# A change to a kernel

A Trainium2 kernel in Tile. Each change is traced through the code before it is run; then its result is given, and at the end why.

## The inputs

From the reference program:

~~~python
D_MODEL = 1024
BATCH = 1
SEQ = 1024
DEPTH = 2
HEAD_DIM = 64
ROT_DIM = HEAD_DIM // 4
ROPE_THETA = 500000.0
BLOCK = 128
NORM_EPS = 1e-6
RWKV_HEADS = 6
RWKV_WIDTH = RWKV_HEADS * HEAD_DIM
DECAY_RANK = 64
ICL_RANK = 64
GN_EPS = 64e-5
DECAY_SCALE = math.exp(-0.5)
DSA_HEADS = 4
DSA_WIDTH = DSA_HEADS * HEAD_DIM
IDX_HEADS = 8
IDX_DIM = 32
IDX_ROT_DIM = IDX_DIM // 4
DSA_TOPK = 256
DIL_WINDOWS = (128, 512, 2048)
DIL_RATES = (1, 4, 16)
DIL_GROUPS = 3
DIL_HEADS_PER_GROUP = 2
DIL_HEADS = DIL_GROUPS * DIL_HEADS_PER_GROUP
DIL_WIDTH = DIL_HEADS * HEAD_DIM
MIX_WIDTH = RWKV_WIDTH + DSA_WIDTH + DIL_WIDTH
PLE_DIM = 256
RWKV_COLS = (RWKV_WIDTH, RWKV_WIDTH, RWKV_WIDTH, RWKV_WIDTH, DECAY_RANK, ICL_RANK)
RWKV_IN_WIDTH = 4 * RWKV_WIDTH + DECAY_RANK + ICL_RANK
DSA_COLS = (DSA_WIDTH, HEAD_DIM, HEAD_DIM, IDX_HEADS * IDX_DIM, IDX_DIM, IDX_HEADS, DSA_WIDTH)
DSA_IN_WIDTH = 2 * DSA_WIDTH + 2 * HEAD_DIM + IDX_HEADS * IDX_DIM + IDX_DIM + IDX_HEADS
def setup_inputs(seed: int = 0) -> dict:
    key = jax.random.key(seed)
    ks = jax.random.split(key, 20)
    f32 = jnp.float32
    nrm = lambda kk, shape, scale: scale * jax.random.normal(kk, shape, f32)
    L = DEPTH
    return {
        'x': nrm(ks[0], (BATCH, SEQ, D_MODEL), 1.0),
        'p': nrm(ks[1], (DEPTH, BATCH, SEQ, PLE_DIM), 1.0),
        'norm_g': 1.0 + nrm(ks[2], (L, D_MODEL), 0.05),
        'w_in': nrm(ks[3], (L, D_MODEL, IN_COLS), D_MODEL ** -0.5),
        'tshift_mu': jax.random.uniform(ks[4], (L, RWKV_IN_WIDTH), f32),
        'rwkv_w0': jax.random.uniform(ks[5], (L, RWKV_WIDTH), f32, -6.0, 1.0),
        'rwkv_w_up': nrm(ks[6], (L, DECAY_RANK, RWKV_WIDTH), DECAY_RANK ** -0.5),
        'rwkv_a0': nrm(ks[7], (L, RWKV_WIDTH), 0.5),
        'rwkv_a_up': nrm(ks[8], (L, ICL_RANK, RWKV_WIDTH), ICL_RANK ** -0.5),
        'rwkv_k_k': 0.85 + nrm(ks[9], (L, RWKV_WIDTH), 0.05),
        'rwkv_k_a': 1.0 + nrm(ks[10], (L, RWKV_WIDTH), 0.05),
        'rwkv_r_k': nrm(ks[11], (L, RWKV_HEADS, HEAD_DIM), 0.1),
        'rwkv_ln_g': 1.0 + nrm(ks[12], (L, RWKV_WIDTH), 0.05),
        'rwkv_ln_b': nrm(ks[13], (L, RWKV_WIDTH), 0.01),
        'w_out': nrm(ks[14], (L, MIX_WIDTH, D_MODEL), 0.5 * MIX_WIDTH ** -0.5),
        'ple_norm_g': 1.0 + nrm(ks[15], (L, D_MODEL), 0.05),
        'ple_w_gate': nrm(ks[16], (L, D_MODEL, D_MODEL), D_MODEL ** -0.5),
        'ple_w_proj': nrm(ks[17], (L, PLE_DIM, D_MODEL), 0.5 * PLE_DIM ** -0.5),
        'final_norm_g': 1.0 + nrm(ks[18], (D_MODEL,), 0.05),
    }
def setup_inputs(seed=0):
    import zlib
    import numpy as np
    out = dict(_drawn_inputs(seed))
    spreads = {}
    factors = {'rwkv_w_up': 5.729,
     'rwkv_k_k': 18.848,
     'rwkv_k_a': 5.14,
     'rwkv_ln_g': 5.996,
     'rwkv_ln_b': 28.68,
     'ple_norm_g': 7.76}
    for name, (base, spread) in spreads.items():
        noise = np.random.default_rng([zlib.crc32(name.encode()), seed]).standard_normal(out[name].shape)
        drawn = base * np.exp(spread * noise) if base else spread * noise
        out[name] = __import__('jax').numpy.asarray(drawn.astype(out[name].dtype))
    for name, factor in factors.items():
        out[name] = (out[name] * factor).astype(out[name].dtype)
    return out
~~~

## The kernel

This version passes the check below. Parts that the changes do not touch are left out, as marked.

~~~python
import math
from contextlib import ExitStack, contextmanager
import numpy as np
import concourse.bass as bass
import concourse.tile as tile
from concourse import mybir
from concourse._compat import with_exitstack
F32 = mybir.dt.float32
F32R = mybir.dt.float32r
BF = mybir.dt.bfloat16
I32 = mybir.dt.int32
AF = mybir.ActivationFunctionType
OP = mybir.AluOpType
AX = mybir.AxisListType
PSUM = bass.MemoryType.PSUM
DRAM = bass.MemoryType.DRAM
SEQ = 1024
D = 1024
DEPTH = 2
NT = SEQ // 128
RATES = (1, 4, 8)
THETA = 500000.0
GN_EPS = 64e-5
# ... lines 24 to 29 stand in the diff
    j = np.arange(SEQ)
    return (j % n) * rate + j // n
def _const_layout():
    parts = []
    def add(name, arr):
        a = np.zeros((128, arr.shape[1]), np.float32)
        a[:arr.shape[0]] = arr
        parts.append((name, a))
    p = np.arange(128)
    add("ident", np.eye(128))
    def rope(order, half):
        inv = (THETA ** (-np.arange(half) / half)).astype(np.float32)
        ang = order.astype(np.float32)[:, None] * inv[None]
        c, s = np.cos(ang.astype(np.float64)), np.sin(ang.astype(np.float64))
        lay = lambda t: t.reshape(NT, 128, 2 * half).transpose(1, 0, 2).reshape(128, -1)
        return lay(np.concatenate([c, c], 1)), lay(np.concatenate([-s, s], 1))
    for g, r in enumerate(RATES):
# ... lines 47 to 49 left out
    c, s = rope(np.arange(SEQ), 4)
    add("ic", c)
    add("is", s)
    k = np.arange(128)
    own = k[None] <= p[:, None]
    add("m_prev", np.where(k[None] >= p[:, None], 0, NEG))
    add("m_own", np.where(own, 0, NEG))
    add("m_two", np.where(own & (k[None] % 2 == p[:, None] % 2), 0, NEG))
    add("m_idx", np.where(own, 0, FLOOR))
    s, t = (p % 64)[:, None], np.arange(64)[None]
    add("gmask", np.concatenate([s < t, s <= t], 1))
    add("bones", (p[:, None] // 64 == np.arange(2)[None]))
# ... lines 62 to 68 stand in the diff
        off += a.shape[1]
    return lay, np.concatenate([a for _, a in parts], 1).astype(np.float32)
LAYOUT, CONSTS = _const_layout()
@with_exitstack
def tile_kernel(ctx, tc, x, p, norm_g, w_in, tshift_mu, rwkv_w0, rwkv_w_up, rwkv_a0, rwkv_a_up, rwkv_k_k,
                rwkv_k_a, rwkv_r_k, rwkv_ln_g, rwkv_ln_b, w_out, ple_norm_g, ple_w_gate, ple_w_proj,
                final_norm_g, consts, out, dbg=None, depth=DEPTH, stop=None):
    nc = tc.nc
# ... lines 77 to 84 stand in the diff
    SP.dma_start(cst, consts)
    def C(name):
        o, n = LAYOUT[name]
        return cst[:, o:o + n]
    ident = C("ident")
    mhalf = cp.tile([128, 1], F32, name="mhalf")
    POOL.memset(mhalf, -0.5)
    def bank(tag, bufs, shape=None, name=None):
        return ps.tile(shape or [128, 512], F32, tag=tag, bufs=bufs, name=name or tag)
# ... lines 94 to 111 stand in the diff
        ACT.copy(H, src)
        DVE.tensor_tensor(L, src, H.bitcast(F32), OP.subtract)
    def rstd_of(dst, ss, scale, eps):
        POOL.tensor_scalar(dst, ss, scale, eps, OP.mult, OP.add)
        POOL.tensor_tensor(dst, dst, mhalf.to_broadcast(list(dst.shape)), OP.pow)
    PRM = {}
    _n = 0
    for nm, cnt in (("mu", 13), ("w0", 3), ("a0", 3), ("kk", 3), ("ka", 3), ("rk", 3), ("lg", 3), ("lb", 3)):
        PRM[nm] = (_n, cnt)
        _n += cnt
    def params(i):
        rows = cp.tile([_n, 128], F32, name="prows")
        srcs = dict(mu=tshift_mu[i], w0=rwkv_w0[i], a0=rwkv_a0[i], kk=rwkv_k_k[i], ka=rwkv_k_a[i],
                    rk=rwkv_r_k[i].rearrange("h d -> (h d)"), lg=rwkv_ln_g[i], lb=rwkv_ln_b[i])
        for nm, (o, cnt) in PRM.items():
            SP.dma_start(rows[o:o + cnt], srcs[nm].rearrange("(a b) -> a b", b=128))
        t = pst()
        PE.transpose(t[:, :_n], rows, ident[:_n, :_n])
        prm = cp.tile([128, 64], F32, name="prm")
        DVE.tensor_copy(prm[:, :_n], t[:, :_n])
        col = {nm: prm[:, o:o + cnt] for nm, (o, cnt) in PRM.items()}
# ... lines 133 to 137 left out
        DVE.tensor_scalar(col["c1"], col["ka"], -0.5, 1.0, OP.mult, OP.add)
        for nm in ("w0", "a0", "kk", "ka"):
            DVE.tensor_scalar(col[nm], col[nm], 0.5, None, OP.mult)
        return col
    yT = dp.tile([D, SEQ], F32, name="yT")
# ... lines 143 to 145 left out
    zr = dp.tile([1664, SEQ], F32, name="zr")
# ... lines 147 to 149 left out
        junk = np_.tile([128, D], BF, name="th", bufs=1)
        ss = np_.tile([128, 2], F32, name="ss", bufs=4)
        ACT.activation(junk, xt, AF.Square, accum_out=ss[:, 0:1])
# ... lines 153 to 160 left out
    def wload(wp, W, cols, rows=D):
# ... lines 162 to 183 left out
    def rope(wk, z, cs, sn, half):
        h = z.shape[2]
        cs = cs.rearrange("p (t o r) -> p t o r", t=NT, o=1)
        sn = sn.rearrange("p (t o r) -> p t o r", t=NT, o=1)
        bc = [128, NT, h, half]
        tmp = wk.tile([128, NT * 4 * 16], F32, name="th")[:, :NT * h * 2 * half]
        tmp = tmp.rearrange("p (t h r) -> p t h r", t=NT, h=h)
# ... lines 191 to 229 left out
        z = dz.tile([128, NT, 256], F32, name="zt", bufs=2)
# ... lines 231 to 239 left out
        z = dz.tile([128, NT, 256], F32, name="zt", bufs=2)
# ... lines 241 to 258 left out
        for nm in ("qS", "kS", "ikS", "iq", "v", "iw"):
# ... lines 260 to 302 left out
                junk = da.tile([128, SEQ], BF, name="bias")
# ... lines 304 to 319 left out
    def dsa_mask(ds, da, d):
# ... lines 321 to 329 left out
        for qb in range(2, NT):
# ... lines 331 to 338 left out
            bias = da.tile([128, SEQ], BF, name="bias")
# ... lines 340 to 348 left out
    def silu2(pool, g):
        n = g.shape[2]
        for t in range(0, NT, 512 // n):
            gg = g[:, t:t + 512 // n]
            th = pool.tile([128, 512 // n, n], F32, name="th")
            ACT.activation(th, gg, AF.Tanh, scale=0.5)
            DVE.scalar_tensor_tensor(gg, th, 1.0, gg, OP.add, OP.mult)
    def dsa_attend(i, da, d):
        qS, kS, v = d["qS"], d["kS"], d["v"]
        for qb in range(NT):
            n = (qb + 1) * 128
            qc = slice(qb * 128, n)
            bias = da.tile([128, SEQ], BF, name="bias", bufs=2)[:, :n]
            SP.dma_start(bias, biasd[qb])
            sg = da.tile([128, 256], F32, name="sg", bufs=2)
            SP.dma_start(sg, sgd[qc])
            st = da.tile([128, 4, 4], F32, name="st", bufs=2)
            o = pso()
            for h in range(4):
                b = psa().rearrange("p a b -> p (a b)")
                for c0 in range(0, n, 512):
                    kc = slice(c0, min(n, c0 + 512))
                    PE.matmul(b[:, kc], qS[:, h, qc], kS[:, 0, kc], start=True, stop=False)
                    PE.matmul(b[:, kc], qS[:64, h, qc], kS[:64, 1, kc], start=False, stop=True)
                pr = da.tile([128, SEQ], F32, name="pr", bufs=2)
                DVE.tensor_tensor_reduce(pr[:, :n], b[:, :n], bias, 1.0, FLOOR, OP.add, OP.max,
                                         accum_out=st[:, 0, h:h + 1])
                POOL.tensor_scalar(st[:, 1, h:h + 1], st[:, 0, h:h + 1], -0.125, None, OP.mult)
                ACT.activation(pr[:, :n], pr[:, :n], AF.Exp, bias=st[:, 1, h:h + 1], scale=0.125,
                               accum_out=st[:, 2, h:h + 1])
                for k0 in range(0, qb + 1, 4):
                    m = min(4, qb + 1 - k0)
                    t = psta()
                    for k in range(m):
                        PE.transpose(t[:, k * 128:(k + 1) * 128], pr[:, (k0 + k) * 128:(k0 + k + 1) * 128], ident)
                    pT = da.tile([128, 512], F32, name="pT", bufs=2)
                    ACT.copy(pT[:, :m * 128], t[:, :m * 128])
                    for k in range(m):
                        PE.matmul(o[:, h * 64:(h + 1) * 64], pT[:, k * 128:(k + 1) * 128], v[:, k0 + k],
# ... lines 388 to 394 stand in the diff
            DVE.tensor_tensor(y, y, sg, OP.mult)
# ... lines 396 to 402 stand in the diff
    def residues(T, rate):
        names = "abcd"[:len(T.shape) - 1]
        lhs = " ".join(names)
        return T.rearrange(f"{lhs} (i r) -> {lhs} r i", r=rate)
    def group_order(rate):
# ... lines 408 to 419 left out
    def dil_group(i, gi, wp, dl, HT, LT, g):
# ... lines 421 to 439 left out
        g["O", gi] = O = dl.tile([128, NT, 128], F32, name=f"O{gi}")
        for tt in range(NT):
# ... lines 442 to 444 left out
            lo = 0 if prev else 128
            kc = slice(tt * 128 - 128 + lo, tt * 128 + 128)
            om, _ = LAYOUT["m_prev"]
            mask = cst[:, om + lo:om + 256] if gi < 2 else C("m_two")
            b = psa()
            pr = dl.tile([128, 2, 256], F32, name="d2", bufs=3)
            nm = dl.tile([128, 2], F32, name="nm", bufs=2)
# ... lines 452 to 475 left out
    def dil_join(dl, g):
# ... lines 477 to 484 left out
        tmp = dl.tile([128, NT, 2], F32, name="jt")
# ... lines 486 to 489 left out
        ACT.activation(e, e, AF.Exp, scale=0.125)
# ... lines 491 to 497 left out
        for gi in range(3):
# ... lines 499 to 505 left out
            O = g["O", gi].rearrange("p t (h e) -> p t h e", h=2)
# ... lines 507 to 510 left out
            for j in range(2):
# ... lines 512 to 516 left out
                else:
                    ACT.copy(yv[:, j * 512 // n:(j + 1) * 512 // n], t.rearrange("p (r i) -> p r i", i=n))
            SP.dma_start(yT[(5 + gi) * 128:(6 + gi) * 128], y)
    def rwkv_z(i, wp, rz, HT, LT, col):
        for f2 in range(0, 13, 2):
            m = min(2, 13 - f2)
            w = wload(wp, w_in[i], [(RW + f2 * 128, m * 128)])
            for e in range(m):
                f = f2 + e
                fc = slice(e * 128, e * 128 + 128)
                z = rz.tile([128, SEQ], F32, name="q4", bufs=3)
                last = rz.tile([128, 1], F32, name="last", bufs=2)
                mu, mu1 = col["mu"][:, f:f + 1], col["mu1"][:, f:f + 1]
                for j in range(2):
                    c = slice(j * 512, j * 512 + 512)
                    b = psz()
                    mm3(b, [((w[k][0][:, fc], w[k][1][:, fc]), (HT[:, k, c], LT[:, k, c])) for k in range(8)])
                    ACT.activation(z[:, c], b, AF.Copy, scale=mu1)
                    DVE.scalar_tensor_tensor(z[:, j * 512 + 1:j * 512 + 512], b[:, :511], mu,
                                             z[:, j * 512 + 1:j * 512 + 512], OP.mult, OP.add)
                    if j == 0:
                        DVE.tensor_scalar(last, b[:, 511:512], mu, None, OP.mult)
                    else:
# ... lines 540 to 718 stand in the diff
        hrow = lambda h: slice(h % 2 * 64, h % 2 * 64 + 64)
        hcol = lambda h: slice(h * 64, h * 64 + 64)
        for c in range(4):
            e, cp_ = c % 2, c // 2
            s0, s1 = S
            br = slice(64 - 64 * e, 128 - 64 * e)
            sp = rk.tile([128, 3, 64], F32, name="sp", bufs=2)
            for h in range(2):
                POOL.tensor_tensor(sp[hrow(h)], s0[hrow(h), :, hrow(h)],
                                   PC[hrow(h), :, c:c + 1].to_broadcast([64, 3, 64]), OP.mult)
            b = psz()
            for pr in range(3):
                for h in (2 * pr, 2 * pr + 1):
                    PE.matmul(b[br, hcol(h)], G[:, e, cp_, h, :64], SV[:, cp_, e, hcol(h)], start=True, stop=False)
                    PE.matmul(b[br, hcol(h)], AR[:, pr, c, :64], s0[:, pr, hrow(h)], start=False, stop=True)
            rs = rk.tile([128, 384], F32, name="rs", bufs=2)
            ACT.copy(rs[br], b[br, :384])
            b = psz()
# ... lines 737 to 750 stand in the diff
                PE.matmul(o, s0[:, h // 2, hrow(h)], AR[:, h // 2, c, 64:], start=False, stop=True)
            ACT.copy(Y[:, :, c * 64:c * 64 + 64], b[:, :192].rearrange("p (r t) -> p r t", r=3))
# ... lines 753 to 773 stand in the diff
            yt = tw.tile([128, 8, 128], F32, name="hn", bufs=2)
            SP.dma_start(yt, yT[:, tk].rearrange("(k p) t -> p k t", p=128))
            split(HT[:, :, tk], LT[:, :, tk], yt)
        xb = tw.tile([128, NT, D], F32, name="xb")
        for tt in range(NT):
            SP.dma_start(xb[:, tt], src[tt * 128:tt * 128 + 128])
        gb = tw.tile([128, D], F32, name="gb")
        SP.dma_start(gb, ple_norm_g[i:i + 1].to_broadcast([128, D]))
        pH = tw.tile([128, 2, SEQ], F32R, name="pH")
        pL = tw.tile([128, 2, SEQ], F32R, name="pL")
        for n in range(4):
            cc = slice(n * 256, n * 256 + 256)
            w = wload(wp, w_out[i], [(n * 256, 256)])
            for tp in range(0, NT, 2):
                b = psz()
# ... lines 789 to 793 left out
                if n == 2:
                    for tt in (tp, tp + 1):
# ... lines 796 to 800 left out
                        tk = slice(tt * 128, tt * 128 + 128)
                        split(pH[:, :, tk], pL[:, :, tk], t[:, :256].rearrange("p (k t) -> p k t", k=2))
                if n == 3:
                    for tt in (tp, tp + 1):
                        norm_tile(tw, xb[:, tt], gb, HT, LT, slice(tt * 128, tt * 128 + 128))
        for n in range(4):
            cc = slice(n * 256, n * 256 + 256)
            wq = wload(wp, ple_w_proj[i], [(n * 256, 256)], rows=256)
            w = wload(wp, ple_w_gate[i], [(n * 256, 256)])
            for tp in range(0, NT, 2):
# ... lines 811 to 814 left out
                b = psz()
# ... lines 816 to 818 left out
                th = tw.tile([128, 512], F32, name="tg", bufs=2)
                ACT.activation(th, b, AF.Tanh, scale=0.5)
                DVE.scalar_tensor_tensor(th, th, 1.0, bp, OP.add, OP.mult)
                xx = xb[:, tp:tp + 2, cc]
                DVE.scalar_tensor_tensor(xx, th.rearrange("p (e c) -> p e c", e=2), 0.5, xx, OP.mult, OP.add)
# ... lines 824 to 829 stand in the diff
            e = min(gens, key=lambda e: (e[2] + 0.5) / e[1])
            e[2] += 1
            try:
                next(e[0])
                yield
            except StopIteration:
                gens.remove(e)
    def seq(*gens):
        for g in gens:
            yield from g
    def trace(g):
        for _ in g:
# ... lines 842 to 856 stand in the diff
                if i == 0:
                    tiles = ((tt, None) for tt in range(NT))
                else:
                    tiles = tail(i - 1, HT, LT, tw, wp, x if i == 1 else xres)
                for tt, xt in tiles:
                    tk = slice(tt * 128, tt * 128 + 128)
                    if xt is None:
                        xt = tw.tile([128, D], F32, name="xt", bufs=4)
                        SP.dma_start(xt, x[tk])
                    elif i < depth:
                        SP.dma_start(xres[tk], xt)
                    if i < depth:
                        norm_tile(tw, xt, gb, HT, LT, tk)
                        continue
                    junk = tw.tile([128, D], BF, name="th", bufs=1)
                    ss = tw.tile([128, 2], F32, name="ss", bufs=4)
                    ACT.activation(junk, xt, AF.Square, accum_out=ss[:, 0:1])
                    rstd_of(ss[:, 1:2], ss[:, 0:1], 1.0 / D, 1e-6)
                    DVE.scalar_tensor_tensor(xt, xt, ss[:, 1:2], gb, OP.mult, OP.mult)
                    SP.dma_start(out[tk], xt)
            if i == depth:
                return
            with psum_phase(2):
                col = params(i)
# ... lines 881 to 891 stand in the diff
                SP.dma_start(sgd.rearrange("(t p) c -> p t c", p=128), sg)
                trace(merge((zs, 13 + 3 * 10), (seq(dsa_select(sp_, zp, d), dsa_mask(ds, zp, d)), 31 + 6)))
                dil_join(zp, g)
# ... lines 895 to 902 stand in the diff
            S = [rk.tile([128, 3, 128], F32, name=f"S{j}") for j in range(2)]
# ... lines 904 to 913 stand in the diff
            return
_INS = ["x", "p", "norm_g", "w_in", "tshift_mu", "rwkv_w0", "rwkv_w_up", "rwkv_a0", "rwkv_a_up", "rwkv_k_k",
        "rwkv_k_a", "rwkv_r_k", "rwkv_ln_g", "rwkv_ln_b", "w_out", "ple_norm_g", "ple_w_gate", "ple_w_proj",
        "final_norm_g"]
def kernel(**inputs):
    import concourse.bacc as bacc
    from concourse.bass_utils import run_bass_kernel_spmd
    nc = bacc.Bacc("TRN2", target_bir_lowering=False, num_devices=1)
    arrays, args = {}, []
    for name in _INS + ["consts"]:
        a = np.ascontiguousarray(CONSTS if name == "consts" else inputs[name])
        arrays[f"in_{name}_dram"] = a
        args.append(nc.dram_tensor(f"in_{name}_dram", a.shape, mybir.dt.from_np(a.dtype), kind="ExternalInput").ap())
    args.append(nc.dram_tensor("out_0_dram", (1, SEQ, D), F32, kind="ExternalOutput").ap())
    with tile.TileContext(nc) as tc:
        tile_kernel(tc, *args)
    r = run_bass_kernel_spmd(nc, [arrays], core_ids=[0])
    return r.results[0]["out_0_dram"]
~~~

## The check

Each version is built for the chip and then run in the instruction-level simulator with its race detector on. The run must end, and the outputs must be finite and agree with the reference within bounds. A version can fail by a data race, a semaphore race, a deadlock, NaN or inf, wrong values, a read of memory that it has not written, or a refusal by the build. The simulator fills memory that was never written with NaN and refuses most reads of bytes that still belong to an earlier tile. Tile gives a tile its slot at its first write; tiles of one tag take their slots in the order in which the code first writes them, while other ready work may be reordered; a deadlock over slots is found when the kernel is built.

## Change 1, to the kernel above

~~~diff
--- before.py
+++ after.py
@@ -24,6 +24,7 @@
 DECAY = math.exp(-0.5)
 NEG = -1e30
 FLOOR = -3e38
+SPLIT = 6
 RW, DS, DL = 0, 1664, 2600
 def _token_order(rate):
     n = SEQ // rate
@@ -62,7 +63,7 @@
     same = p[:, None] // 64 == k[None] // 64
     add("bsum", same)
     add("cmat", np.eye(128) - same / 64.0)
-    add("reset", np.repeat((np.arange(512) % 64 > 0)[None], 128, 0))
+    add("reset", np.repeat((np.arange(768) % 64 > 0)[None], 128, 0))
     off, lay = 0, {}
     for name, a in parts:
         lay[name] = (off, a.shape[1])
@@ -77,8 +78,8 @@
     PE, ACT, DVE, POOL, SP = nc.tensor, nc.scalar, nc.vector, nc.gpsimd, nc.sync
     dbg = dbg or (lambda name, ap: None)
     x, out = x[0], out[0]
-    cp = ctx.enter_context(tc.tile_pool(name="cp", bufs=1))
-    ps = ctx.enter_context(tc.tile_pool(name="ps", bufs=1, space=PSUM))
+    cp = ctx.enter_context(tc.tile_pool(name="cp", bufs=1, reuse_waits="tile"))
+    ps = ctx.enter_context(tc.tile_pool(name="ps", bufs=1, space=PSUM, reuse_waits="tile"))
     ph = [None, 0]
     dp = ctx.enter_context(tc.tile_pool(name="dp", bufs=1, space=DRAM))
     cst = cp.tile([128, CONSTS.shape[1]], F32, name="cst")
@@ -94,18 +95,16 @@
     def psz():
         return bank("z", 2)
     def pst():
-        return ph[0].tile([128, 512], F32, name="t", bufs=ph[1])
+        return ph[0].tile([128, 512], F32, name="t", bufs=2)
     def psta():
         return ph[0].tile([128, 512], F32, name="ta", bufs=1)
     @contextmanager
     def psum_phase(wide):
-        with tc.tile_pool(name="ph", bufs=1, space=PSUM) as pool:
+        with tc.tile_pool(name="ph", bufs=1, space=PSUM, reuse_waits="tile") as pool:
             ph[:] = pool, wide
             yield
     def psa():
         return ph[0].tile([128, 2, 512], F32, name="a", bufs=ph[1])
-    def psr():
-        return ph[0].tile([128, 512], F32, name="r", bufs=1)
     def pso():
         return ph[0].tile([128, 512], F32, name="o", bufs=1)
     def split(H, L, src):
@@ -388,7 +387,7 @@
                                   start=k0 + k == 0, stop=k0 + k == qb)
                 yield
             DVE.reciprocal(st[:, 3], st[:, 2])
-            y = da.tile([128, 256], F32, name="y", bufs=2)
+            y = da.tile([128, 256], F32, name="y")
             DVE.scalar_tensor_tensor(y.rearrange("p (h e) -> p h e", h=4), o[:, :256].rearrange("p (h e) -> p h e", h=4),
                                      0.5, st[:, 3].rearrange("p (h o) -> p h o", o=1).to_broadcast([128, 4, 64]),
                                      OP.mult, OP.mult)
@@ -396,7 +395,7 @@
             t = psta()
             for j in range(2):
                 PE.transpose(t[:, j * 128:(j + 1) * 128], y[:, j * 128:(j + 1) * 128], ident)
-            yt = da.tile([128, 256], F32, name="yt", bufs=2)
+            yt = da.tile([128, 256], F32, name="yt")
             ACT.copy(yt, t[:, :256])
             SP.dma_start(yT[3 * 128:5 * 128, qc].rearrange("(j p) t -> p j t", p=128),
                          yt.rearrange("p (j t) -> p j t", j=2))
@@ -540,179 +539,189 @@
                         POOL.tensor_tensor(z[:, 512:513], z[:, 512:513], last, OP.add)
                 SP.dma_start(zr[f * 128:f * 128 + 128], z)
                 yield
-    def rwkv_prep(i, hf, rk, R, col, lora):
-        tc0 = hf * 256
+    def rwkv_prep(hf, rk, R, col, lora):
+        tk = slice(hf * 256, hf * 256 + 256)
+        PC = R["PC"] = rk.tile([128, 3, 4], F32, name="PC", bufs=3)
+        AR = R["AR"] = rk.tile([128, 3, 4, 128], F32, name="AR", bufs=2)
+        BK = R["BK"] = rk.tile([128, 3, 2, 256], F32, name="BK")
+        t2 = R["t2"] = rk.tile([128, 3, 256], F32, name="t2", bufs=3)
+        wide = lambda: rk.tile([128, 3, 256], F32, name="w2", bufs=6)
+        one = lambda nm, pr: col[nm][:, pr:pr + 1]
+        ch = lambda t: t.rearrange("p r (c s) -> p r c s", s=64)
+        wa = rk.tile([128, 256], F32, name="wa")
+        SP.dma_start(wa, zr[1536:1664, tk])
+        k, r, v = (rk.tile([128, 3, 256], F32, name="z" + nm) for nm in "krv")
+        R["v"] = v
+        for j, t in ((1, k), (0, r), (2, v)):
+            SP.dma_start(t, zr[j * 384:j * 384 + 384, tk].rearrange("(r p) t -> p r t", p=128))
+        ACT.activation(wa[:64], wa[:64], AF.Tanh)
+        def product(lhsT, rhs, use):
+            t = pst(), pst()
+            for pr in range(3):
+                o = t[pr // 2][:, pr % 2 * 256:pr % 2 * 256 + 256]
+                PE.matmul(o, lhsT(pr), rhs(pr), start=True, stop=True)
+            for pr in range(3):
+                use(pr, t[pr // 2][:, pr % 2 * 256:pr % 2 * 256 + 256])
+        fc = lambda pr: slice(pr * 128, pr * 128 + 128)
+        x1, ta, cum, P, iP = wide(), wide(), wide(), wide(), wide()
+        product(lambda pr: lora[:64, fc(pr)], lambda pr: wa[:64],
+                lambda pr, b: ACT.activation(x1[:, pr], b, AF.Tanh, scale=0.5, bias=one("w0", pr)))
+        DVE.tensor_scalar(x1, x1, 1.0, None, OP.add)
+        fl = lambda t: t.rearrange("p r t -> p (r t)")
+        DVE.tensor_tensor_scan(fl(cum), C("reset"), fl(x1), 0.0, OP.mult, OP.add)
+        yield
+        product(lambda pr: lora[64:, fc(pr)], lambda pr: wa[64:],
+                lambda pr, b: ACT.activation(ta[:, pr], b, AF.Tanh, scale=0.5, bias=one("a0", pr)))
+        sq = wide()
+        for pr in range(3):
+            ACT.activation(sq[:, pr], k[:, pr], AF.Square, scale=one("kk", pr))
+        inv = headsum_rstd(rk, sq, 4.0, 1e-24, OP.max)
+        ACT.activation(P, cum, AF.Exp, scale=-0.5 * DECAY)
+        ACT.activation(iP, cum, AF.Exp, scale=0.5 * DECAY)
+        POOL.tensor_copy(PC, ch(P)[:, :, :, 63])
+        yield
+        ke, kh = wide(), wide()
+        for pr in range(3):
+            DVE.tensor_scalar(ke[:, pr], ta[:, pr], one("ka", pr), one("c1", pr), OP.mult, OP.add)
+        DVE.tensor_tensor(ke, ke, k, OP.mult)
+        for pr in range(3):
+            DVE.scalar_tensor_tensor(kh[:, pr], k[:, pr], one("kk", pr), inv(pr), OP.mult, OP.mult)
+        yield
+        DVE.scalar_tensor_tensor(AR[:, :, :, 1:64], ch(kh)[:, :, :, 1:], -2.0, ch(P)[:, :, :, :63], OP.mult, OP.mult)
+        POOL.tensor_scalar(AR[:, :, :, 0], ch(kh)[:, :, :, 0], -2.0, None, OP.mult)
+        DVE.tensor_tensor(AR[:, :, :, 64:], ch(r), ch(P), OP.mult)
+        DVE.scalar_tensor_tensor(kh, ta, 1.0, kh, OP.add, OP.mult)
+        pair = lambda t: t.rearrange("p r (c s) -> p r c s", s=128)
+        DVE.tensor_tensor(BK[:, :, :, 64:192], pair(kh), pair(iP), OP.mult)
+        for e in range(2):
+            half = lambda t: pair(t)[:, :, :, e * 64:e * 64 + 64]
+            POOL.tensor_tensor(BK[:, :, :, e * 192:e * 192 + 64], half(ke), half(iP), OP.mult)
+        yield
+        for pr in range(3):
+            DVE.scalar_tensor_tensor(ke[:, pr], ke[:, pr], one("rk", pr), r[:, pr], OP.mult, OP.mult)
+        product(lambda pr: C("bsum"), lambda pr: ke[:, pr],
+                lambda pr, b: DVE.tensor_tensor(t2[:, pr], b, v[:, pr], OP.mult))
+        yield
+    def rwkv_cross(rk, R):
+        v, BK, AR = R["v"], R["BK"], R["AR"]
         G = R["G"] = rk.tile([128, 2, 2, 6, 128], F32, name="G", bufs=2)
-        AR = R["AR"] = rk.tile([128, 3, 4, 128], F32, name="AR", bufs=2)
         BKt = R["BKt"] = rk.tile([128, 4, 3, 128], F32, name="BKt", bufs=2)
         SV = R["SV"] = rk.tile([128, 2, 2, 384], F32, name="SV", bufs=2)
         POOL.memset(SV[:64, :, 1], 0.0)
         POOL.memset(SV[64:, :, 0], 0.0)
-        PC = R["PC"] = rk.tile([128, 3, 4], F32, name="PC", bufs=2)
-        wa = rk.tile([128, 256], F32, name="w2", bufs=8)
-        SP.dma_start(wa, zr[1536:1664, tc0:tc0 + 256])
-        ACT.activation(wa[:64], wa[:64], AF.Tanh)
         gm = C("gmask").rearrange("p (a b c) -> p a b c", a=1, b=1).to_broadcast([128, 2, 2, 128])
-        ch = lambda t: t.rearrange("p (c s) -> p c s", s=64)
         for pr in range(3):
-            fc = slice(pr * 128, pr * 128 + 128)
-            one = lambda nm: col[nm][:, pr:pr + 1]
-            zt = {}
-            for j, nm in enumerate("rkvg"):
-                zt[nm] = rk.tile([128, 256], F32, name="z" + nm, bufs=1)
-                SP.dma_start(zt[nm], zr[j * 384 + pr * 128:j * 384 + pr * 128 + 128, tc0:tc0 + 256])
-            r, k, v, g = (zt[nm] for nm in "rkvg")
-            b = psz()[:, :256]
-            PE.matmul(b, lora[:64, fc], wa[:64], start=True, stop=True)
-            cum = rk.tile([128, 256], F32, name="w2", bufs=8)
-            x1 = rk.tile([128, 256], F32, name="w2", bufs=8)
-            ACT.activation(x1, b, AF.Tanh, scale=0.5, bias=one("w0"))
-            DVE.tensor_scalar(x1, x1, 1.0, None, OP.add)
-            DVE.tensor_tensor_scan(cum, C("reset")[:, :256], x1, 0.0, OP.mult, OP.add)
-            P = rk.tile([128, 256], F32, name="w2", bufs=8)
-            iP = rk.tile([128, 256], F32, name="w2", bufs=8)
-            ACT.activation(P, cum, AF.Exp, scale=-0.5 * DECAY)
-            ACT.activation(iP, cum, AF.Exp, scale=0.5 * DECAY)
-            POOL.tensor_copy(PC[:, pr], ch(P)[:, :, 63])
-            yield
-            b = psz()[:, :256]
-            PE.matmul(b, lora[64:, fc], wa[64:], start=True, stop=True)
-            ta = rk.tile([128, 256], F32, name="w2", bufs=8)
-            ACT.activation(ta, b, AF.Tanh, scale=0.5, bias=one("a0"))
-            ke = rk.tile([128, 256], F32, name="w2", bufs=8)
-            DVE.tensor_scalar(ke, ta, one("ka"), one("c1"), OP.mult, OP.add)
-            DVE.tensor_tensor(ke, ke, k, OP.mult)
-            sq = rk.tile([128, 256], F32, name="w2", bufs=8)
-            ACT.activation(sq, k, AF.Square, scale=one("kk"))
-            inv = headsum_rstd(rk, sq, 4.0, 1e-24, OP.max)
-            kh = rk.tile([128, 256], F32, name="w2", bufs=8)
-            DVE.scalar_tensor_tensor(kh, k, one("kk"), inv, OP.mult, OP.mult)
-            yield
-            a_ = AR[:, pr, :, :64]
-            DVE.scalar_tensor_tensor(a_[:, :, 1:], ch(kh)[:, :, 1:], -2.0, ch(P)[:, :, :63], OP.mult, OP.mult)
-            POOL.tensor_scalar(a_[:, :, 0], ch(kh)[:, :, 0], -2.0, None, OP.mult)
-            DVE.tensor_tensor(AR[:, pr, :, 64:], ch(r), ch(P), OP.mult)
-            DVE.scalar_tensor_tensor(kh, ta, 1.0, kh, OP.add, OP.mult)
-            BK = rk.tile([128, 2, 256], F32, name="BK")
-            pair = lambda t: t.rearrange("p (c s) -> p c s", s=128)
-            DVE.tensor_tensor(BK[:, :, 64:192], pair(kh), pair(iP), OP.mult)
-            for e in range(2):
-                half = lambda t: pair(t)[:, :, e * 64:e * 64 + 64]
-                POOL.tensor_tensor(BK[:, :, e * 192:e * 192 + 64], half(ke), half(iP), OP.mult)
-            yield
-            DVE.scalar_tensor_tensor(ke, ke, one("rk"), r, OP.mult, OP.mult)
-            b = psz()[:, :256]
-            PE.matmul(b, C("bsum"), ke, start=True, stop=True)
-            t2 = R["t2", pr] = rk.tile([128, 256], F32, name=f"t2{pr}", bufs=2)
-            DVE.tensor_tensor(t2, b, v, OP.mult)
-            th = rk.tile([128, 256], F32, name="w2", bufs=8)
-            ACT.activation(th, g, AF.Tanh, scale=0.5)
-            sg = R["sg", pr] = rk.tile([128, 256], F32, name=f"sg{pr}", bufs=2)
-            DVE.scalar_tensor_tensor(sg, th, 1.0, g, OP.add, OP.mult)
-            yield
-            t = pst()[:, :256]
-            for c in range(2):
-                PE.transpose(t[:, c * 128:c * 128 + 128], v[:, c * 128:c * 128 + 128], ident)
-            t = t.rearrange("p (c f) -> p c f", c=2)
             for e in range(2):
                 h = slice(e * 64, e * 64 + 64)
-                ACT.copy(SV[h, :, e, fc], t[h])
-            t = pst()
-            for c in range(4):
-                PE.transpose(t[:, c * 128:c * 128 + 128], BK[:, c // 2, c % 2 * 128:c % 2 * 128 + 128], ident)
-            ACT.copy(BKt[:, :, pr], t.rearrange("p (c f) -> p c f", c=4))
-            yield
-            for e in range(2):
-                h = slice(e * 64, e * 64 + 64)
-                b = psz()
+                b = pst()
                 for c in range(4):
-                    PE.matmul(b[:, c * 128:c * 128 + 128], BK[h, c // 2, c % 2 * 128:c % 2 * 128 + 128],
+                    PE.matmul(b[:, c * 128:c * 128 + 128], BK[h, pr, c // 2, c % 2 * 128:c % 2 * 128 + 128],
                               AR[h, pr, c], start=True, stop=True)
                 DVE.tensor_tensor(G[:, :, :, 2 * pr + e].rearrange("p a c f -> p c a f"),
                                   b.rearrange("p (c a f) -> p c a f", c=2, a=2), gm, OP.mult)
             yield
+        for pr in range(3):
+            t = pst()
+            for c in range(4):
+                PE.transpose(t[:, c * 128:c * 128 + 128], BK[:, pr, c // 2, c % 2 * 128:c % 2 * 128 + 128], ident)
+            ACT.copy(BKt[:, :, pr], t.rearrange("p (c f) -> p c f", c=4))
+        for c in range(2):
+            t = pst()
+            for pr in range(3):
+                PE.transpose(t[:, pr * 128:pr * 128 + 128], v[:, pr, c * 128:c * 128 + 128], ident)
+            for e in range(2):
+                h = slice(e * 64, e * 64 + 64)
+                ACT.copy(SV[h, c, e], t[h, :384])
+        yield
     def headsum_rstd(rk, sq, scale, low, op):
-        s = psr()
+        s = pst()
         for c in range(2):
-            PE.matmul(s[:, 2 * c:2 * c + 2], sq[:, c * 128:c * 128 + 128], C("bones"), start=True, stop=True)
-        st = rk.tile([128, 4], F32, name="hst", bufs=2)
-        DVE.tensor_scalar(st, s[:, :4], scale, low, OP.mult, op)
-        POOL.tensor_tensor(st, st, mhalf.to_broadcast([128, 4]), OP.pow)
-        bc = rk.tile([128, 4, 64], F32, name="w2", bufs=8)
-        POOL.tensor_copy(bc, st.rearrange("p (c o) -> p c o", o=1).to_broadcast([128, 4, 64]))
-        t = pst()[:, :256]
-        for c in range(2):
-            PE.transpose(t[:, c * 128:c * 128 + 128], bc[:, 2 * c:2 * c + 2].rearrange("p h e -> p (h e)"), ident)
-        return t
-    def rwkv_inverse(hf, rk, R):
+            for pr in range(3):
+                o = (c * 3 + pr) * 2
+                PE.matmul(s[:, o:o + 2], sq[:, pr, c * 128:c * 128 + 128], C("bones"), start=True, stop=True)
+        st = rk.tile([128, 12], F32, name="hst", bufs=2)
+        DVE.tensor_scalar(st, s[:, :12], scale, low, OP.mult, op)
+        POOL.tensor_tensor(st, st, mhalf.to_broadcast([128, 12]), OP.pow)
+        bc = rk.tile([128, 12, 64], F32, name="bc")
+        POOL.tensor_copy(bc, st.rearrange("p (c o) -> p c o", o=1).to_broadcast([128, 12, 64]))
+        t = pst(), pst()
+        for pr in range(3):
+            for c in range(2):
+                o = pr % 2 * 256 + c * 128
+                i0 = (c * 3 + pr) * 2
+                PE.transpose(t[pr // 2][:, o:o + 128], bc[:, i0:i0 + 2].rearrange("p h e -> p (h e)"), ident)
+        return lambda pr: t[pr // 2][:, pr % 2 * 256:pr % 2 * 256 + 256]
+    def rwkv_inverse(hf, rk, R, AT):
         G = R["G"]
         base = lambda e: 64 - 64 * e
-        blk, blx, blt = (dp.tile([4, 12, 32, 32], F32, name=n, bufs=2) for n in ("blk", "blx", "blt"))
-        for e in range(2):
-            for u in range(2):
+        blk = dp.tile([2, 2, 12, 32, 32], F32, name="blk", bufs=2)
+        blx = dp.tile([2, 2, 12, 32, 16], F32, name="blx", bufs=2)
+        blt = dp.tile([2, 2, 2, 12, 16, 32], F32, name="blt", bufs=2)
+        for u in range(2):
+            for e in range(2):
                 rows = slice(base(e) + 32 * u, base(e) + 32 * u + 32)
-                SP.dma_start(blk[2 * e + u].rearrange("q s t -> s q t"),
+                SP.dma_start(blk[u, e].rearrange("q s t -> s q t"),
                              G[rows, e, :, :, 32 * u:32 * u + 32].rearrange("s c h t -> s (c h) t"))
-        AT = rk.tile([48, 32, 32], F32, name="w4", bufs=4)
-        X = rk.tile([48, 32, 32], F32, name="w4", bufs=4)
-        SP.dma_start(AT, blk.rearrange("g q s t -> (g q) s t"))
+        for par in range(2):
+            SP.dma_start(AT[64 * par:64 * par + 48], blk.rearrange("u e q s t -> (u e q) s t"))
+        X = rk.tile([112, 16, 32], F32, name="X")
         yield
         POOL.memset(X, 0.0)
-        POOL.memset(X.rearrange("p t s -> p (t s)")[:, ::33], 1.0)
-        tmps = [rk.tile([48, 32, 32], F32, name="w4", bufs=4) for _ in range(2)]
+        POOL.memset(X[:64].rearrange("p i t -> p (i t)")[:, ::34], 1.0)
+        POOL.memset(X[64:].rearrange("p i t -> p (i t)")[:, 1::34], 1.0)
+        tmps = [rk.tile([112, 16, 32], F32, name=f"xt{k}") for k in range(2)]
         for j in range(31):
-            for eng, tmp, c0, c1 in ((DVE, tmps[0], 0, min(j + 1, 8)), (POOL, tmps[1], 8, j + 1)):
+            for eng, tmp, c0, c1 in ((DVE, tmps[0], 0, min(j // 2 + 1, SPLIT)), (POOL, tmps[1], SPLIT, j // 2 + 1)):
                 n, m = 31 - j, c1 - c0
                 if m <= 0:
                     continue
-                tm = tmp.rearrange("p t s -> p (t s)")[:, :n * m].rearrange("p (t s) -> p t s", s=m)
-                eng.tensor_tensor(tm, AT[:, j, j + 1:].rearrange("p (t o) -> p t o", o=1).to_broadcast([48, n, m]),
-                                  X[:, j:j + 1, c0:c1].to_broadcast([48, n, m]), OP.mult)
-                eng.tensor_tensor(X[:, j + 1:, c0:c1], X[:, j + 1:, c0:c1], tm, OP.add)
+                tm = tmp.rearrange("p i t -> p (i t)")[:, :n * m].rearrange("p (i t) -> p i t", i=m)
+                eng.tensor_tensor(tm, AT[:, j:j + 1, j + 1:].to_broadcast([112, m, n]),
+                                  X[:, c0:c1, j:j + 1].to_broadcast([112, m, n]), OP.mult)
+                eng.tensor_tensor(X[:, c0:c1, j + 1:], X[:, c0:c1, j + 1:], tm, OP.add)
             if j % 8 == 7:
                 yield
-        tmp = tmps[0]
-        DVE.tensor_copy(tmp, X.rearrange("p t s -> p s t"))
-        SP.dma_start(blx.rearrange("g q s t -> (g q) s t"), X)
-        SP.dma_start(blt.rearrange("g q s t -> (g q) s t"), tmp)
+        Xn = tmps[0].rearrange("p i t -> p (i t)").rearrange("p (t i) -> p t i", i=16)
+        DVE.tensor_copy(Xn, X.rearrange("p i t -> p t i"))
         TT = R["TT"] = rk.tile([128, 2, 6, 64], F32, name="TT", bufs=2)
-        XA = rk.tile([128, 2, 6, 32], F32, name="XA")
-        T1 = rk.tile([128, 2, 6, 32], F32, name="T1")
-        rd = lambda t, g: t[g].rearrange("q s t -> s q t")
+        XA = rk.tile([128, 12, 2, 16], F32, name="XA")
         fl = lambda t: t.rearrange("s c h t -> s (c h) t")
+        for par in range(2):
+            SP.dma_start(blt[par].rearrange("u e q i t -> (u e q) i t"), X[64 * par:64 * par + 48])
+            SP.dma_start(blx[par].rearrange("e q t i -> (e q) t i"), Xn[64 * par:64 * par + 24])
         for e in range(2):
             lo = slice(base(e), base(e) + 32)
             hi = slice(base(e) + 32, base(e) + 64)
-            SP.dma_start(fl(XA[lo]), rd(blx, 2 * e))
-            SP.dma_start(fl(TT[lo, :, :, :32]), rd(blt, 2 * e))
-            SP.dma_start(fl(TT[hi, :, :, 32:]), rd(blt, 2 * e + 1))
+            for par in range(2):
+                SP.dma_start(XA[lo, :, par], blx[par, e].rearrange("q t i -> t q i"))
+                SP.dma_start(fl(TT[lo.start + par:lo.stop:2, :, :, :32]), blt[par, 0, e].rearrange("q i t -> i q t"))
+                SP.dma_start(fl(TT[hi.start + par:hi.stop:2, :, :, 32:]), blt[par, 1, e].rearrange("q i t -> i q t"))
             POOL.memset(TT[hi, :, :, :32], 0.0)
         yield
-        for cp2 in range(1):
-            cs = slice(2 * cp2, 2 * cp2 + 2)
-            b = pst()[:, :384].rearrange("p (c h s) -> p c h s", c=2, h=6)
-            for c in range(2):
-                for h in range(6):
-                    for e in range(2):
-                        lo = slice(base(e), base(e) + 32)
-                        hi = slice(base(e) + 32, base(e) + 64)
-                        cp_ = 2 * cp2 + c
-                        PE.matmul(b[hi, c, h], G[lo, e, cp_, h, 32:64], XA[lo, cp_, h], start=True, stop=True)
-            for e in range(2):
-                hi = slice(base(e) + 32, base(e) + 64)
-                ACT.copy(T1[hi, cs], b[hi])
-            b = pst()[:, :384].rearrange("p (c h s) -> p c h s", c=2, h=6)
-            for c in range(2):
-                for h in range(6):
-                    for e in range(2):
-                        lo = slice(base(e), base(e) + 32)
-                        hi = slice(base(e) + 32, base(e) + 64)
-                        cp_ = 2 * cp2 + c
-                        PE.matmul(b[lo, c, h], T1[hi, cp_, h], TT[hi, cp_, h, 32:], start=True, stop=True)
-            for e in range(2):
-                lo = slice(base(e), base(e) + 32)
-                ACT.copy(TT[lo, cs, :, 32:], b[lo])
-            yield
+        R["XA"] = XA
+    def rwkv_merge(rk, R):
+        G, TT, XA = R["G"], R["TT"], R["XA"]
+        base = lambda e: 64 - 64 * e
+        lo = lambda e: slice(base(e), base(e) + 32)
+        hi = lambda e: slice(base(e) + 32, base(e) + 64)
+        T1 = rk.tile([128, 2, 6, 32], F32, name="T1")
+        b = psz()[:, :384].rearrange("p (c h s) -> p c h s", c=2, h=6)
+        for c in range(2):
+            for h in range(6):
+                for e in range(2):
+                    PE.matmul(b[hi(e), c, h], G[lo(e), e, c, h, 32:64],
+                              XA[lo(e), c * 6 + h].rearrange("p a i -> p (a i)"), start=True, stop=True)
+        for e in range(2):
+            ACT.copy(T1[hi(e)].rearrange("p c h (i a) -> p (c h) i a", a=2),
+                     b[hi(e)].rearrange("p c h (a i) -> p (c h) i a", a=2))
+        b = psz()[:, :384].rearrange("p (c h s) -> p c h s", c=2, h=6)
+        for c in range(2):
+            for h in range(6):
+                for e in range(2):
+                    PE.matmul(b[lo(e), c, h], T1[hi(e), c, h], TT[hi(e), c, h, 32:], start=True, stop=True)
+        for e in range(2):
+            ACT.copy(TT[lo(e), :, :, 32:], b[lo(e)])
+        yield
     def rwkv_chain(hf, rk, R, S):
         G, AR, BKt, SV, PC, TT = (R[n] for n in ("G", "AR", "BKt", "SV", "PC", "TT"))
         Y = R["Y"] = rk.tile([128, 3, 256], F32, name="Y", bufs=2)
@@ -737,14 +746,14 @@
             for h in range(6):
                 PE.matmul(b[br, hcol(h)], TT[br, cp_, h], rs[br, hcol(h)], start=True, stop=True)
             ACT.copy(SV[br, cp_, e], b[br, :384])
-            b = psr()
+            b = psz()
             for h in range(6):
                 PE.matmul(b[hrow(h), h // 2 * 64:h // 2 * 64 + 64], BKt[:, c, h // 2, hrow(h)],
                           SV[:, cp_, e, hcol(h)], start=True, stop=True)
             for h in range(6):
                 DVE.scalar_tensor_tensor(s1[hrow(h), h // 2, hrow(h)], b[hrow(h), h // 2 * 64:h // 2 * 64 + 64],
                                          PC[hrow(h), h // 2, c:c + 1], sp[hrow(h), h // 2], OP.mult, OP.add)
-            b = psr()
+            b = psz()
             for h in range(6):
                 o = b[hrow(h), h // 2 * 64:h // 2 * 64 + 64]
                 PE.matmul(o, SV[:, cp_, e, hcol(h)], G[:, e, cp_, h, 64:], start=True, stop=False)
@@ -753,21 +762,28 @@
             S.reverse()
             yield
     def rwkv_out(hf, rk, R, col):
+        dv = rk.tile([128, 3, 256], F32, name="dv")
+        g = rk.tile([128, 3, 256], F32, name="zg")
+        sg = rk.tile([128, 3, 256], F32, name="sg")
+        SP.dma_start(g, zr[1152:1536, hf * 256:hf * 256 + 256].rearrange("(r p) t -> p r t", p=128))
+        ACT.activation(sg, g, AF.Tanh, scale=0.5)
+        DVE.scalar_tensor_tensor(sg, sg, 1.0, g, OP.add, OP.mult)
+        sq = R["Y"]
         for pr in range(3):
-            one = lambda nm: col[nm][:, pr:pr + 1]
-            b = psz()[:, :256]
+            b = pst()[:, :256]
             PE.matmul(b, C("cmat"), R["Y"][:, pr], start=True, stop=True)
-            dv = rk.tile([128, 256], F32, name="w2", bufs=8)
-            sq = rk.tile([128, 256], F32, name="w2", bufs=8)
-            ACT.copy(dv, b)
-            ACT.activation(sq, b, AF.Square)
-            inv = headsum_rstd(rk, sq, 1.0 / 64, GN_EPS, OP.add)
-            DVE.tensor_tensor(dv, dv, inv, OP.mult)
-            DVE.tensor_scalar(dv, dv, one("lg"), one("lb"), OP.mult, OP.add)
-            POOL.tensor_tensor(dv, dv, R["t2", pr], OP.add)
-            DVE.scalar_tensor_tensor(dv, dv, 0.5, R["sg", pr], OP.mult, OP.mult)
-            SP.dma_start(yT[pr * 128:pr * 128 + 128, hf * 256:hf * 256 + 256], dv)
-            yield
+            ACT.copy(dv[:, pr], b)
+        yield
+        POOL.tensor_tensor(sq, dv, dv, OP.mult)
+        inv = headsum_rstd(rk, sq, 1.0 / 64, GN_EPS, OP.add)
+        for pr in range(3):
+            DVE.tensor_tensor(dv[:, pr], dv[:, pr], inv(pr), OP.mult)
+            DVE.tensor_scalar(dv[:, pr], dv[:, pr], col["lg"][:, pr:pr + 1], col["lb"][:, pr:pr + 1], OP.mult, OP.add)
+        yield
+        POOL.tensor_tensor(dv, dv, R["t2"], OP.add)
+        DVE.scalar_tensor_tensor(dv, dv, 0.5, sg, OP.mult, OP.mult)
+        SP.dma_start(yT[:384, hf * 256:hf * 256 + 256].rearrange("(r p) t -> p r t", p=128), dv)
+        yield
     def tail(i, HT, LT, tw, wp, src):
         for h in range(NT):
             tk = slice(h * 128, h * 128 + 128)
@@ -824,6 +840,14 @@
                 if n == 3:
                     yield tp, xb[:, tp]
                     yield tp + 1, xb[:, tp + 1]
+    def urgent(g, ahead):
+        while True:
+            with tc.high_priority(ahead):
+                try:
+                    next(g)
+                except StopIteration:
+                    return
+            yield
     def merge(*gens):
         gens = [[g, n, 0] for g, n in gens]
         while gens:
@@ -842,15 +866,15 @@
             pass
     for i in range(depth + 1):
         ds_ = ExitStack()
-        ds = ds_.enter_context(tc.tile_pool(name="ds", bufs=1)) if i < depth else None
+        ds = ds_.enter_context(tc.tile_pool(name="ds", bufs=1, reuse_waits="tile")) if i < depth else None
         with ExitStack() as act:
-            hp = act.enter_context(tc.tile_pool(name="hp", bufs=1))
-            wp = act.enter_context(tc.tile_pool(name="wp", bufs=1))
+            hp = act.enter_context(tc.tile_pool(name="hp", bufs=1, reuse_waits="tile"))
+            wp = act.enter_context(tc.tile_pool(name="wp", bufs=1, reuse_waits="tile"))
             HT = hp.tile([128, 8, SEQ], F32R, name="HT")
             LT = hp.tile([128, 8, SEQ], F32R, name="LT")
             with ExitStack() as cur:
                 cur.enter_context(psum_phase(2))
-                tw = cur.enter_context(tc.tile_pool(name="tw", bufs=1))
+                tw = cur.enter_context(tc.tile_pool(name="tw", bufs=1, reuse_waits="tile"))
                 gb = tw.tile([128, D], F32, name="gbn")
                 SP.dma_start(gb, norm_g[i:i + 1].to_broadcast([128, D]) if i < depth else
                              final_norm_g.rearrange("(o d) -> o d", o=1).to_broadcast([128, D]))
@@ -881,11 +905,11 @@
             dbg("HT", HT.bitcast(F32))
             with ExitStack() as cur:
                 cur.enter_context(psum_phase(2))
-                sp_ = cur.enter_context(tc.tile_pool(name="sp", bufs=1))
-                with tc.tile_pool(name="dz", bufs=1) as dz:
+                sp_ = cur.enter_context(tc.tile_pool(name="sp", bufs=1, reuse_waits="tile"))
+                with tc.tile_pool(name="dz", bufs=1, reuse_waits="tile") as dz:
                     d = dsa_z(i, wp, ds, dz, HT, LT)
                     trace(dsa_index(sp_, dz, d))
-                zp = cur.enter_context(tc.tile_pool(name="zp", bufs=1))
+                zp = cur.enter_context(tc.tile_pool(name="zp", bufs=1, reuse_waits="tile"))
                 g = {}
                 zs = seq(rwkv_z(i, wp, zp, HT, LT, col), *[dil_group(i, gi, wp, zp, HT, LT, g) for gi in range(3)])
                 sg = gate_token(wp, zp, w_in[i], [(DS + 680, 256)], HT, LT, natural, "vg", 1)
@@ -895,8 +919,8 @@
                 dbg("zr", zr)
         with ExitStack() as cur:
             cur.enter_context(psum_phase(1))
-            rk = cur.enter_context(tc.tile_pool(name="rk", bufs=1))
-            da = cur.enter_context(tc.tile_pool(name="da", bufs=1))
+            rk = cur.enter_context(tc.tile_pool(name="rk", bufs=1, reuse_waits="tile"))
+            da = cur.enter_context(tc.tile_pool(name="da", bufs=1, reuse_waits="tile"))
             lora = rk.tile([128, 384], F32, name="lora")
             SP.dma_start(lora[:64], rwkv_w_up[i])
             SP.dma_start(lora[64:], rwkv_a_up[i])
@@ -904,10 +928,20 @@
             for s_ in S:
                 POOL.memset(s_, 0.0)
             Rs = [{} for _ in range(4)]
-            before = lambda q: seq(rwkv_prep(i, q, rk, Rs[q], col, lora), rwkv_inverse(q, rk, Rs[q]))
-            after = lambda q: seq(rwkv_chain(q, rk, Rs[q], S), rwkv_out(q, rk, Rs[q], col))
-            rw = seq(before(0), *[merge((after(q), 7), (before(q + 1), 24)) for q in range(3)], after(3))
-            trace(merge((rw, 24 * 4 + 7 * 4), (dsa_attend(i, da, d), 32)))
+            AT = rk.tile([112, 32, 32], F32, name="AT")
+            POOL.memset(AT[32:64], 0.0)
+            E = lambda q: urgent(rwkv_prep(q, rk, Rs[q], col, lora), 1000)
+            P = lambda q: urgent(rwkv_cross(rk, Rs[q]), 2000)
+            V = lambda q: urgent(rwkv_inverse(q, rk, Rs[q], AT), 3000)
+            M = lambda q: urgent(rwkv_merge(rk, Rs[q]), 4000)
+            K = lambda q: urgent(rwkv_chain(q, rk, Rs[q], S), 4000)
+            O = lambda q: urgent(rwkv_out(q, rk, Rs[q], col), 1000)
+            rw = seq(E(0), P(0), merge((V(0), 5), (seq(E(1), P(1)), 9)), M(0),
+                     merge((K(0), 4), (seq(V(1), E(2)), 10)), M(1),
+                     merge((K(1), 4), (seq(P(2), V(2), E(3), O(0)), 17)), M(2),
+                     merge((K(2), 4), (seq(P(3), V(3), O(1)), 12)), M(3),
+                     merge((K(3), 4), (O(2), 3)), O(3))
+            trace(merge((rw, 100), (dsa_attend(i, da, d), 32)))
             dbg("yT", yT)
         ds_.close()
         if stop == "mix":
~~~

### Trace

1. Hunks.
- `SPLIT = 6`; `reset` grows from 512 to 768 columns.
- SBUF and PSUM pools get `reuse_waits="tile"`.
- `pst` is fixed at `bufs=2`; `psr` (tag `r`) goes.
- `y` and `yt` fall to one slot.
- `rwkv_prep` works on all three `pr` at once: tag `w2` is [128,3,256] with 6 slots, PSUM comes from `pst`.
- New `rwkv_cross` holds G, BKt, SV.
- `headsum_rstd` takes three `t` tiles and returns a lambda.
- `rwkv_inverse` uses 112 partitions, a shared `AT`, new DRAM layouts and partition-stepped TT loads.
- New `rwkv_merge`; the chain uses `psz` only.
- `rwkv_out` is widened and reuses `R["Y"]` as `sq`.
- `urgent`, and a new trace order.

2. PSUM in `psum_phase(1)`: z 2 banks, t 2, ta 1, a 2, o 1, total 8. Before, t 1 and r 1 gave the same. In phase 2, t already had 2. It fits.

3. SBUF per partition, KiB, rk: PC 0.19, AR 12, BK 6, t2 9, w2 18, wa 1, zk/zr/zv 9, G 24, BKt 12, SV 12, hst 0.13, bc 3, X 2, xt 4, TT 6, XA 1.5, T1 1.5, Y 6, sp 1.5, rs 3, dv/zg/sg 9, lora 1.5, S 3, AT 4: about 149. da: bias 4, sg 2, st 0.13, pr 8, pT 4, y and yt 2: about 20. The `ds` contents and some constants are left out, so no total can be formed.

4. Tag `w2`, 6 slots, order of first writes: x1, cum, ta, sq, P, iP, ke, kh. Can ke and kh find slots? x1 is last read by the scan, sq by the `bones` matmuls, cum by the two Exp. All three end without ke or kh, so P, iP, ta, ke, kh leave five live. The next prep's x1 follows tiles whose readers are already traced. No cycle.

5. Tag `t`, 2 slots, inside one prep. `product` takes two tiles, each freed by its `use`. In `headsum_rstd`, s is freed by `DVE.tensor_scalar(st, s[:, :12], ...)`; both `t` tiles are then held until the `kh` instructions of the next segment. kh needs k and a `w2` slot, neither tied to `t`. So a `pst` user traced in that gap waits until kh finishes.

6. Who traces `pst` in such a gap? In `merge((V(0), 5), (seq(E(1), P(1)), 9))` V uses no PSUM. In the K merges, E, P and O run inside one `seq`, and K and M use `psz`. `dsa_attend` uses ta, a, o. In `rwkv_out`, `inv(pr)` is read in the same segment. The gap stays empty.

7. One-slot tiles across quarters. BK, zv: written by E(q), last read by P(q). Trace order is E0 P0, E1 P1, then E2 in the second merge, P2 in the third before E3, P3 in the fourth. Every P(q) precedes E(q+1). XA: V(q) writes, M(q) reads, V(q+1) is traced after M(q). X, xt: freed within V. dv, zg, sg: O(q) runs in sequence.

8. Two- and three-slot tiles.
- AR: E(1) takes slot two. E(2) needs AR(0), freed by K(0), merged beside it. With keys (n+0.5)/4 and (n+0.5)/10, K's four steps fall at 0.125 to 0.875; E(2)'s AR write is step index 8 (V gives 6 yields: 1, three at j=7, 15, 23, one final makes 5; so index 5+3=8), key 0.85, just before K's last step at 0.875. Could that lock? K(0) c=3 needs psz, sp, rs and S, none held by E(2). E(2) at that point holds w2 tiles only, its `t` tiles having gone with kh. The slot comes at the first write, and K's instructions stay schedulable, so the AR write only waits.
- E(3) writes AR at index 4+5+3=12, key 0.735, against K(1)'s last at 0.875: same argument.
- G, BKt, SV: P(2) needs slot 0, freed by K(0), traced earlier. P(3) follows K(1).
- TT: V(2) needs TT(0), free after K(0).
- t2, 3 slots: E(3) writes t2(3) before O(0) is traced, and O(0) is the reader of `R["t2"]` for quarter 0.

9. Follow t2. Live: t2(0), t2(1), t2(2); none of O(0..2) is traced before E(3) in `seq(P(2), V(2), E(3), O(0))`. The fourth tile needs t2(0) released, whose last reader is `POOL.tensor_tensor(dv, dv, R["t2"], OP.add)` in O(0)'s third segment. E(3)'s last segment is `product(... DVE.tensor_tensor(t2[:, pr], b, v[:, pr], OP.mult))`. Its matmuls write both `t` slots (pr 0, 1 into t[0], pr 2 into t[1]); both are freed only by the DVE writes into t2(3), which wait for a t2 slot.

10. O(0) begins with `b = pst()[:, :256]` and the `cmat` matmul, tag `t`. Tiles of one tag are first written in code order, so O(0)'s `t` tiles come after the two product tiles of E(3). The product tiles hold both slots until t2(3) is written; t2(3) waits for t2(0); t2(0) waits for dv; dv waits for a `t` slot. Priorities cannot break this, since the order within a tag is fixed. The cycle is certain, and a slot deadlock is found at build.

11. PC, 3 slots: PC(3) needs PC(0), freed by K(0). Y, 2 slots: K(2) needs Y(0), freed by O(0), traced earlier; it hangs only through step 10.

12. Inverse values. AT rows 0:48 and 64:112 are loaded, 32:64 zeroed once; the load overwrites 32:48, so all 112 are written. `::34` from 0 marks (i, t=2i), from 1 marks (i, 2i+1), 16 each. Columns up to j//2 cover source rows ≤ j; for par 1 and even j the extra X element is 0. `Xn[64*par:+24]` is u=0. The T1 copy turns (a, i) into s=2i+a. Consistent.

13. Operand legality. `TT[lo.start + par:lo.stop:2]` steps two partitions in dim 0 of a DMA destination; the Trainium skill's page "DMA: Bandwidth & Descriptors" warns of partition steps in later dims and does not say whether a step of 2 in dim 0 is accepted. This line is traced in V(0), so a refusal at the call there would come before scheduling. The signatures taking `reuse_waits` and `high_priority(ahead)` are not printed.

14. Forecast. The t2/`t` cycle of steps 9 and 10 follows from the printed lines on every schedule. The refusal in step 13 is only possible. A deadlock found at build is expected.

Verdict before the run: it deadlocks (chance of passing: 7 in 100).

### Result

The version deadlocked.

~~~text
DeadlockException: Deadlock detected!
Tile zg_7873 (needed by I-7875, InstDMACopy from kernel.py::768) is waiting for a slot of tag 'zg' (without tag= or offset=, a tile's tag is its name) of pool 'rk' (bufs=1); all of that tag's slots are held by zg_7621.
Tile sg_7622 (needed by I-7624, InstActivation from kernel.py::769) is waiting for a slot of tag 'sg' (without tag= or offset=, a tile's tag is its name) of pool 'rk' (bufs=1); all of that tag's slots are held by sg_6928.
Tile t2_6720 (needed by I-6923, InstTensorTensor from kernel.py::603) is waiting for a slot of tag 't2' (without tag= or offset=, a tile's tag is its name) of pool 'rk' (bufs=3); all of that tag's slots are held by t2_5105, t2_5308, t2_6035.
Tile t_6932 (needed by I-6933, InstMatmult from kernel.py::774) is waiting for a slot of tag 't' (without tag= or offset=, a tile's tag is its name) of pool 'ph' (bufs=2); all of that tag's slots are held by t_6918, t_6919.
Tile Y_7146 (needed by I-7199, InstTensorCopy from kernel.py::761) is waiting for a slot of tag 'Y' (without tag= or offset=, a tile's tag is its name) of pool 'rk' (bufs=2); all of that tag's slots are held by Y_5751, Y_6378.
Tile z_7462 (needed by I-7463, InstMatmult from kernel.py::741) is waiting for a slot of tag 'z' (without tag= or offset=, a tile's tag is its name) of pool 'ps' (bufs=2); all of that tag's slots are held by z_7186, z_7336.
If the tiles on a line above must be live at the same time, raise bufs= for their tag or give some of them another tag.
  line 962, in kernel: with tile.TileContext(nc) as tc:
~~~

## Trying a fix

Steps 9 and 10 found it: t2_6720 is E(3)'s fourth t2, blocked by t2_5105, t2_5308, t2_6035; t_6918 and t_6919 are its product tiles, t_6932 O(0)'s. Tracing O(0) before E(3) releases quarter 0's t2 without spending SBUF on a fourth slot.

~~~diff
--- before.py
+++ after.py
@@ -939,5 +939,5 @@
             rw = seq(E(0), P(0), merge((V(0), 5), (seq(E(1), P(1)), 9)), M(0),
                      merge((K(0), 4), (seq(V(1), E(2)), 10)), M(1),
-                     merge((K(1), 4), (seq(P(2), V(2), E(3), O(0)), 17)), M(2),
+                     merge((K(1), 4), (seq(P(2), V(2), O(0), E(3)), 17)), M(2),
                      merge((K(2), 4), (seq(P(3), V(3), O(1)), 12)), M(3),
                      merge((K(3), 4), (O(2), 3)), O(3))
~~~

O(0) needs only Y(0), t2(0) and its own tiles, so it can finish before E(3) takes its product tiles. The merge keeps 17 steps and space is unchanged. E(3)'s AR write moves to index 15, key 0.912, after K(1)'s last at 0.875. O(1) and O(2) then find zg and sg free, and K(2) finds Y. A race or wrong values that the deadlock hid remain possible, but the traced values looked consistent. Chance of passing: 73 in 100.

The patched version passed the check.

The run confirms that the cycle is gone; the patched version was not run on a chip. The patch cures the fault. It gives up E(3)'s place ahead of O(0): E(3)'s `t` tiles now queue behind O(0)'s. "O(0) needs only Y(0), t2(0) and its own tiles" is false: it also reads `zr`, `col` and the constants.

## Why change 1 failed

The check's stated rule decides it: tiles of one tag are first written in code order, so a tile cannot pass blocked tiles of its tag that are written before it in the code. The kernel before the change finished tracing `after(q)` before `before(q + 2)`, so `bufs=2` for each `t2{pr}` sufficed there.

On a chip. The build stops while the instructions are being ordered, so no program exists and nothing reaches a chip.

The trace in hindsight. Steps 9 and 10 decided it, and the Y line of the message matches step 11. Step 8 has two false phrases. "V gives 6 yields": it gives 5 (one, three at j = 7, 15, 23, one last), the count the step then used for index 8. "holds w2 tiles only": E(2) also holds `zr`, `zv` and a `PC` slot (`zk`, last read by the `kh` writes, has gone with the `t` tiles); K(0) needs none of these. Step 10's "O(0) begins with" is false: the load of `g` and the two writes of `sg` come before the `cmat` matmul. They take no `t` tile, so the cycle stands. Step 13's doubt over the build is settled: the patched version keeps the partition-stepped `TT` loads, `reuse_waits` and `high_priority`, and it passes. Step 3 had no total because lines were left out; the pass shows the space fits.

To carry over. When pipeline stages are reordered, count for each tag the tiles written before the last reader of the oldest of them is traced, against `bufs`. Where the count exceeds it, check whether the releasing stage waits in turn on the blocked write, by data or by a tag of which that write keeps slots held or an earlier tile unwritten.
